# A change to a kernel

A Trainium2 kernel in Tile. Each change is traced through the code before it is run; then its result is given, and at the end why.

## The inputs

From the reference program:

~~~python
D_MODEL = 1024
BATCH = 1
SEQ = 1024
DEPTH = 2
N_MIXERS = 4
GROUP_WIDTH = D_MODEL // N_MIXERS
HEAD_DIM = 64
N_GROUP_HEADS = GROUP_WIDTH // HEAD_DIM
D_FF = 4 * D_MODEL
N_MOD = 6
RMS_EPS = 1e-6
NEG_INF = -1e30
ROPE_THETA = 500000.0
ROPE_DIM = HEAD_DIM // 4
CONV_WIDTH = 3
CMP_BLOCK = 32
CMP_STRIDE = 16
CMP_HIDDEN = 2 * HEAD_DIM
SLC_BLOCK = 64
N_SLC = 16
N_INIT_BLOCKS = 1
N_LOCAL_BLOCKS = 2
FORCE_BONUS = 1e4
WINDOW = 512
Q_BLOCK = 128
N_BRANCH = 3
GLA_DK = HEAD_DIM // 2
GLA_DV = HEAD_DIM
GLA_RANK = 16
GLA_TAU = 16.0
GLA_CHUNK = 64
GMLP_CHUNK = 128
GMLP_DIM = GROUP_WIDTH // N_GROUP_HEADS
SPLIT_SIZES = (
    GROUP_WIDTH, GROUP_WIDTH, GROUP_WIDTH,
    GROUP_WIDTH, 2 * N_BRANCH * HEAD_DIM, N_BRANCH * N_GROUP_HEADS,
    N_GROUP_HEADS * GLA_DK, N_GROUP_HEADS * GLA_DK,
    N_GROUP_HEADS * GLA_DV, N_GROUP_HEADS * GLA_DV, GLA_RANK,
    GROUP_WIDTH, GROUP_WIDTH,
)
D_IN_PROJ = sum(SPLIT_SIZES)
kernel_name = 'hybrid_parallel_group_block'
def setup_inputs(seed: int = 0) -> dict:
    key = jax.random.key(seed)
    ks = jax.random.split(key, 20)
    nrm = lambda k, shape, s: jax.random.normal(k, shape, jnp.float32) * s
    positions = (jax.random.randint(ks[2], (BATCH, 1), 0, SEQ, dtype=jnp.int32)
                 + jnp.arange(SEQ, dtype=jnp.int32)[None, :])
    return {
        'x': nrm(ks[0], (BATCH, SEQ, D_MODEL), 1.0),
        'c': nrm(ks[1], (BATCH, D_MODEL), 1.0),
        'positions': positions,
        'w_in': nrm(ks[3], (DEPTH, D_MODEL, D_IN_PROJ), D_MODEL ** -0.5),
        'conv_w': nrm(ks[4], (DEPTH, CONV_WIDTH, GROUP_WIDTH), CONV_WIDTH ** -0.5),
        'cmp_pos': nrm(ks[5], (DEPTH, 2, CMP_BLOCK, HEAD_DIM), 0.1),
        'cmp_w1': nrm(ks[6], (DEPTH, 2, CMP_BLOCK * HEAD_DIM, CMP_HIDDEN), (CMP_BLOCK * HEAD_DIM) ** -0.5),
        'cmp_w2': nrm(ks[7], (DEPTH, 2, CMP_HIDDEN, HEAD_DIM), CMP_HIDDEN ** -0.5),
        'gla_gate_w2': nrm(ks[8], (DEPTH, GLA_RANK, N_GROUP_HEADS * GLA_DK), GLA_RANK ** -0.5),
        'gla_gate_b': nrm(ks[9], (DEPTH, N_GROUP_HEADS * GLA_DK), 0.1),
        'gmlp_ws': nrm(ks[10], (DEPTH, N_GROUP_HEADS, GMLP_CHUNK, GMLP_CHUNK), 0.5 * GMLP_CHUNK ** -0.5),
        'gmlp_b': 1.0 + nrm(ks[11], (DEPTH, N_GROUP_HEADS, GMLP_CHUNK), 0.1),
        'grp_gain': 1.0 + nrm(ks[12], (DEPTH, D_MODEL), 0.1),
        'w_o': nrm(ks[13], (DEPTH, D_MODEL, D_MODEL), D_MODEL ** -0.5),
        'norm_g': 1.0 + nrm(ks[14], (DEPTH, 4, D_MODEL), 0.1),
        'w_mod': nrm(ks[15], (DEPTH, D_MODEL, N_MOD * D_MODEL), D_MODEL ** -0.5),
        'b_mod': nrm(ks[16], (DEPTH, N_MOD * D_MODEL), 0.02),
        'w_up': nrm(ks[17], (DEPTH, D_MODEL, D_FF), D_MODEL ** -0.5),
        'w_down': nrm(ks[18], (DEPTH, D_FF, D_MODEL), D_FF ** -0.5),
    }
def setup_inputs(seed=0):
    import zlib
    import numpy as np
    out = dict(_drawn_inputs(seed))
    spreads = {}
    factors = {'cmp_pos': 3.356}
    for name, (base, spread) in spreads.items():
        noise = np.random.default_rng([zlib.crc32(name.encode()), seed]).standard_normal(out[name].shape)
        drawn = base * np.exp(spread * noise) if base else spread * noise
        out[name] = __import__('jax').numpy.asarray(drawn.astype(out[name].dtype))
    for name, factor in factors.items():
        out[name] = (out[name] * factor).astype(out[name].dtype)
    return out
~~~

## The kernel

This version passes the check below. Parts that the changes do not touch are left out, as marked.

~~~python
from contextlib import ExitStack
import concourse.bass as bass
import concourse.tile as tile
from concourse import mybir
from concourse._compat import with_exitstack
F32 = mybir.dt.float32
F32R = mybir.dt.float32r
I32 = mybir.dt.int32
AF = mybir.ActivationFunctionType
ALU = mybir.AluOpType
AX = mybir.AxisListType.X
PSUM = bass.MemoryType.PSUM
DRAM = bass.MemoryType.DRAM
DEPTH = 2
T = 512
LATER = {(0, 0): 0, (0, 1): 800, (1, 0): 800, (1, 1): 800}
TT = ("mm", "mm", "t")
NEG = -1e30
EPS = 1e-6
G = 4
NGRP = 32 // G
SHUF = list(range(8, 16)) + list(range(8)) + list(range(16, 32))
TWO_PI = 6.283185307179586
MAGIC = 12582912.0
SIN_C = [1.0 / 6227020800, -1.0 / 39916800, 1.0 / 362880, -1.0 / 5040, 1.0 / 120, -1.0 / 6]
COS_C = [1.0 / 479001600, -1.0 / 3628800, 1.0 / 40320, -1.0 / 720, 1.0 / 24, -1.0 / 2]
# ... lines 27 to 30 left out
def trunk_kernel(ctx, tc, xT, c, pos, freq, sel, w_in, conv_w, cmp_pos, cmp_w1, cmp_w2,
# ... lines 32 to 35 left out
    V, A, P, PE = nc.vector, nc.scalar, nc.gpsimd, nc.tensor
    dma = nc.sync.dma_start
    def pool(name, bufs=1, **k):
        return ctx.enter_context(tc.tile_pool(name=name, bufs=bufs, **k))
    def region(name, side="left"):
        return tc.tile_pool(name=name, bufs=1, reuse_waits="tile", side=side)
    const = pool("const")
    hp = pool("h")
    work = pool("work")
    dram = pool("dram", space=DRAM)
    psum = pool("psum", space=PSUM)
    def ps(tag, shape=(128, 512)):
        return psum.tile(list(shape), F32, name="ps_" + tag, tag=tag,
                         bufs={"mm": 2, "ff": 2, "s": 2, "t": 1, "pv": 1}[tag])
    def nt():
        return work.tile([128, T], F32, name="nt", tag="nt", bufs=3)
    def otile():
        return work.tile([128, T], F32, name="of", tag="of", bufs=6)
    def htile():
        return hp.tile([128, T], F32R, name="h", tag="h", bufs=32)
    A.preload_act_table_set("natural_log_exp_and_others")
    ident = const.tile([128, 128], F32, name="ident")
    ones = const.tile([128, 128], F32, name="ones")
    bones = const.tile([128, 128], F32, name="bones")
    tri = const.tile([128, 128], F32, name="tri")
    cm = const.tile([128, 512], F32, name="cm")
    fm = const.tile([128, 128], F32, name="fm")
    cmpm = const.tile([128, 88], F32, name="cmpm")
    eps = const.tile([128, 1], F32, name="eps")
    V.memset(eps, EPS)
    V.memset(ones, 1.0)
    P.affine_select(out=ident, in_=ones, pattern=[[1, 128]], compare_op=ALU.is_equal,
                    fill=0.0, base=0, channel_multiplier=-1)
# ... lines 69 to 71 left out
    P.affine_select(out=tri, in_=bones, pattern=[[1, 128]], compare_op=ALU.is_ge,
                    fill=0.0, base=0, channel_multiplier=-1)
    V.memset(cm, 0.0)
    P.affine_select(out=fm, in_=cm[:, 0:128], pattern=[[1, 128]], compare_op=ALU.is_gt,
                    fill=NEG, base=0, channel_multiplier=-1)
    P.affine_select(out=cmpm, in_=cm[:, 0:88], pattern=[[-16, 88]], compare_op=ALU.is_ge,
                    fill=NEG, base=881, channel_multiplier=1)
    P.affine_select(out=cm[:, 384:512], in_=cm[:, 384:512], pattern=[[-1, 128]],
                    compare_op=ALU.is_ge, fill=NEG, base=0, channel_multiplier=1)
    par = []
    for l in range(DEPTH):
        d = {}
        for name, shape in (("ng", [128, 4, 8]), ("bmod", [128, 48]), ("conv", [128, 3, 2]),
                            ("gain", [128, 8]), ("mod", [128, 6, 8]),
                            ("A1", [128, 8]), ("G1", [128, 8]), ("A2", [128, 8]), ("G2", [128, 8])):
            d[name] = const.tile(shape, F32, name=f"{name}{l}")
        par.append(d)
    def load_params(l, names, load=dma):
        src = {"ng": norm_g, "bmod": b_mod, "conv": conv_w, "gain": gains}
        for n in names:
            load(out=par[l][n], in_=src[n][l])
    KS = const.tile([128, 1024], F32R, name="KS")
    KW = const.tile([128, 1024], F32R, name="KW")
    VS = const.tile([128, 8, 128], F32R, name="VS")
    VW = const.tile([128, 8, 128], F32R, name="VW")
    KC = const.tile([128, 2, 64], F32, name="KC")
    VC = const.tile([64, 128], F32R, name="VC")
    conv_halo = const.tile([128, 2, 2], F32, name="conv_halo")
    cmp_halo = const.tile([128, 2, 16], F32, name="cmp_halo")
    posb = [const.tile([128, 2, 1], F32, name=f"posb{l}") for l in range(DEPTH)]
    sel4 = const.tile([128, 32], F32, name="sel4")
    V.tensor_tensor(out=sel4, in0=ident[:, 0:32], in1=ident[:, 32:64], op=ALU.add)
    for q in (2, 3):
        V.tensor_tensor(out=sel4, in0=sel4, in1=ident[:, 32 * q:32 * q + 32], op=ALU.add)
    st_carry = const.tile([128, 64], F32, name="st_carry")
    V.memset(KC, 0.0)
    def sub(out, a, b):
        V.tensor_tensor(out=out, in0=a, in1=b, op=ALU.subtract)
    def mul(out, a, b, eng=V):
        eng.tensor_tensor(out=out, in0=a, in1=b, op=ALU.mult)
    def add(out, a, b, eng=V):
        eng.tensor_tensor(out=out, in0=a, in1=b, op=ALU.add)
    def stt(out, a, s, b, op0, op1):
        V.scalar_tensor_tensor(out=out, in0=a, scalar=s, in1=b, op0=op0, op1=op1)
    def load(tile, src):
        dma(out=tile, in_=src)
        return tile
    def logsig(out, x, tmp):
        A.activation(tmp, x, AF.Abs)
        A.activation(tmp, tmp, AF.Exp, scale=-1.0)
        A.activation(tmp, tmp, AF.Ln, bias=1.0)
        stt(out, x, 0.0, tmp, ALU.min, ALU.subtract)
    RAWB = {"a": 3, "f": 5, "b": 3}
    HLB = {"a": 4, "f": 6, "b": 4}
    lane_pool = {"a": work}
    def wraw(lane, src, shape):
        raw = lane_pool[lane].tile(shape, F32, name="raw_" + lane, tag="raw_" + lane, bufs=RAWB[lane])
        dma(out=raw, in_=src)
        return raw
    def wtile(lane, shape):
        return lane_pool[lane].tile(shape, F32R, name="w_" + lane, tag="w_" + lane, bufs=HLB[lane])
    def wunit(lane, src, shape):
        raw = wraw(lane, src, shape)
        hi = wtile(lane, shape)
        A.copy(hi, raw)
        lo = wtile(lane, shape)
        sub(lo, raw, hi.bitcast(F32))
        return hi, lo
    beside = {}
    def mm3(ps_ap, wh, wl, xh, xl, start, stop):
        PE.matmul(ps_ap, wh, xh, start=start, stop=False)
        PE.matmul(ps_ap, wh, xl, start=False, stop=False)
        PE.matmul(ps_ap, wl, xh, start=False, stop=stop)
    def gemm(ps_ap, lane, src, h, order=(0, 1, 2, 3, 4, 5, 6, 7)):
        for kh in (order[0] // 4, order[4] // 4):
            hi, lo = wunit(lane, src[:, 4 * kh:4 * kh + 4, :], [128, 4, 128])
            if lane in beside:
                next(beside[lane], None)
            for kk in order:
                if kk // 4 == kh:
                    k = kk % 4
                    mm3(ps_ap, hi[:, k, :], lo[:, k, :], h[kk][0], h[kk][1],
                        kk == order[0], kk == order[7])
    def rms_R(tiles, inv_n, pt="t", cs=slice(0, T), mk=nt):
        acc = mk()[:, cs]
        A.activation(acc, tiles[0][:, cs], AF.Square)
        for t in tiles[1:]:
            sq = mk()[:, cs]
            A.activation(sq, t[:, cs], AF.Square)
            add(acc, acc, sq)
        p = ps(pt)[:, cs]
        with tc.high_priority(offset=400):
            PE.matmul(p, ones, acc, start=True, stop=True)
            return rstd(p, inv_n, mk()[:, cs])
    def rstd(p, inv_n, R):
        A.activation(R, p, AF.Ln, bias=eps, scale=inv_n)
        A.activation(R, R, AF.Exp, scale=-0.5)
        return R
    def make_h(xt, R, Ac, shc):
        h = []
        for k in range(8):
            t = nt()
            stt(t, xt[k], Ac[:, k:k + 1], R, ALU.mult, ALU.mult)
            hi, lo = htile(), htile()
            A.activation(hi, t, AF.Identity, bias=shc[:, k:k + 1])
            stt(lo, t, shc[:, k:k + 1], hi.bitcast(F32), ALU.add, ALU.subtract)
            h.append((hi, lo))
        return h
    def group_out(y, pt, gain):
        R = rms_R(y, 1.0 / 256, pt)
        for k in range(2):
            stt(y[k], y[k], gain[:, k:k + 1], R, ALU.mult, ALU.mult)
        return y
    def split(t):
        hi, lo = htile(), htile()
        A.copy(hi, t)
        sub(lo, t, hi.bitcast(F32))
        return hi, lo
    def residual(y, Gc, R, xo, xnew, cs=slice(0, T)):
        for k in range(8):
            yk = y[k][:, cs]
            stt(yk, yk, Gc[:, k:k + 1], R, ALU.mult, ALU.mult)
            add(yk, yk, xo(k)[:, cs])
            dma(out=xnew[:, k, cs], in_=yk)
    cond = const.tile([128, 1024], F32, name="cond")
    def mod_dot(l, j, k, mk, acc):
        raw = mk(w_mod[l, 8 * j + k], [128, 1024])
        V.tensor_tensor_reduce(out=raw, in0=raw, in1=cond, scale=1.0, scalar=0.0,
                               op0=ALU.mult, op1=ALU.add, accum_out=acc)
    def mod_half(l, j, k, mk):
        mp = work.tile([128, 2], F32, name="mp", tag="mp", bufs=4)
        for kh in range(2):
            raw = mk(w_mod[l, 8 * j + k, :, kh * T:kh * T + T], [128, T])
            V.tensor_tensor_reduce(out=raw, in0=raw, in1=cond[:, kh * T:kh * T + T], scale=1.0, scalar=0.0,
                                   op0=ALU.mult, op1=ALU.add, accum_out=mp[:, kh:kh + 1])
        stt(par[l]["mod"][:, j, k:k + 1], mp[:, 0:1], mp[:, 1:2], par[l]["bmod"][:, 8 * j + k:8 * j + k + 1],
            ALU.add, ALU.add)
    def mod_scale(l, j, ks):
        d = par[l]
        m = d["mod"][:, j, ks]
        if j in (1, 4):
            stt(d["A1" if j == 1 else "A2"][:, ks], m, 1.0, d["ng"][:, 0 if j == 1 else 2, ks],
                ALU.add, ALU.mult)
        if j in (2, 5):
            mul(d["G1" if j == 2 else "G2"][:, ks], m, d["ng"][:, 1 if j == 2 else 3, ks])
    EARLY = (10, 17, 18, 19, 20, 21)
    def start():
        d = par[0]
        early = {}
        with region("kw", "right") as kw, region("rp") as rp, region("su") as su:
            def mk(src, shape):
                t = su.tile(shape, F32, name="mw", tag="mw", bufs=6)
                dma(out=t, in_=src)
                return t
            def wload(n, kh):
                raw = kw.tile([128, 4, 128], F32, name="raw_k", tag="raw_k", bufs=6)
                dma(out=raw, in_=w_in[0, n, :, 4 * kh:4 * kh + 4, :])
                return raw
            def wsplit(raw):
                hi, lo = (hp.tile([128, 4, 128], F32R, name="w_k", tag="h", bufs=32) for _ in range(2))
                A.copy(hi, raw)
                P.tensor_tensor(out=lo, in0=raw, in1=hi.bitcast(F32), op=ALU.subtract)
                return hi, lo
            def mload(k):
                return [mk(w_mod[0, 8 * j + k], [128, 1024]) for j in (0, 1)]
            halves = [slice(hf * T, hf * T + T) for hf in range(2)]
            for c_ in halves:
                dma(out=cond[:, c_], in_=c[:, c_].to_broadcast([128, T]))
            load_params(0, ("ng", "bmod"), P.dma_start)
            small = rope_loads(rp)
            mws = {0: mload(0)}
            xt = load_x(0)
            raws = [wload(n, 0) for n in EARLY]
            mws[1] = mload(1)
            for c_ in halves:
                t1, t2 = (su.tile([128, T], F32, name="ct", tag="ct", bufs=4) for _ in range(2))
                logsig(t2, cond[:, c_], t1)
                A.activation(t2, t2, AF.Exp)
                mul(cond[:, c_], cond[:, c_], t2)
            p = ps("t")
            for k in range(8):
                sq = nt()
                A.activation(sq, xt[k], AF.Square)
                PE.matmul(p, ones, sq, start=k == 0, stop=k == 7)
            R = rstd(p, 1.0 / 1024, su.tile([128, T], F32, name="R0"))
            ws = {n: wsplit(r) for n, r in zip(EARLY, raws)}
            for k in range(8):
                mul(xt[k], xt[k], R, eng=P)
            bm = d["bmod"].rearrange("p (j k) -> p j k", k=8)
            hs = []
            for k in range(8):
                ma = work.tile([128, 2, 1], F32, name="ma", tag="ma", bufs=4)
                for j, raw in enumerate(mws.pop(k)):
                    V.tensor_tensor_reduce(out=raw, in0=raw, in1=cond, scale=1.0, scalar=0.0,
                                           op0=ALU.mult, op1=ALU.add, accum_out=ma[:, j, :])
                add(d["mod"][:, 0:2, k:k + 1], ma, bm[:, 0:2, k:k + 1])
                mod_scale(0, 1, slice(k, k + 1))
                if k + 2 < 8:
                    mws[k + 2] = mload(k + 2)
                if k == 1:
                    raws = [wload(n, 1) for n in EARLY]
                t = nt()
                A.activation(t, xt[k], AF.Identity, scale=d["A1"][:, k:k + 1], bias=d["mod"][:, 0, k:k + 1])
                hs.append(split(t))
                for i, n in enumerate(EARLY):
                    if k == 0:
                        early[n] = ps(("mm", "mm", "ff", "ff", "s", "s")[i])
                    hi, lo = ws[n]
                    mm3(early[n], hi[:, k % 4, :], lo[:, k % 4, :], hs[k][0], hs[k][1], k == 0, k == 7)
                if k == 3:
                    ws = {n: wsplit(r) for n, r in zip(EARLY, raws)}
            rope_tables(rp, *small)
        load_params(0, ("conv", "gain"), P.dma_start)
        load_params(1, ("ng", "bmod", "conv", "gain"), P.dma_start)
        return hs, early
    def mods_now(l, js, lane):
        for j in js:
            for k in range(8):
                mod_half(l, j, k, lambda src, shape: wraw(lane, src, shape))
                if k == 7:
                    mod_scale(l, j, slice(0, 8))
                yield
    def mods_steps(todo, skip):
        for _ in range(skip):
            yield
        for l, j in todo:
            for k in range(8):
                mod_half(l, j, k, lambda src, shape: wraw("f", src, shape))
                if k == 7:
                    mod_scale(l, j, slice(0, 8))
                yield
    cosd = dram.tile([2, 128, T], F32, name="cosd")
    sind = dram.tile([2, 128, T], F32, name="sind")
    def rope_loads(rp):
        fr = rp.tile([128, 1, 8], F32, name="fr")
        P.dma_start(out=fr, in_=freq.unsqueeze(0).to_broadcast([128, 1, 8]))
        sl = rp.tile([17, 256], F32, name="sl")
        P.dma_start(out=sl, in_=sel)
        pi = rp.tile([128, 8, 1], I32, name="pi")
        P.dma_start(out=pi, in_=pos.unsqueeze(2))
        return fr, sl, pi
    def rope_tables(rp, fr, sl, pi):
        if True:
            def tk(n):
                return rp.tile([128, 8, 8], F32, name=n)
            pf = rp.tile([128, 8, 1], F32, name="pf")
            V.tensor_copy(pf, pi)
            a, n, x2, sn, cs = tk("a"), tk("n"), tk("x2"), tk("sn"), tk("cs")
            mul(a, pf.to_broadcast([128, 8, 8]), fr.to_broadcast([128, 8, 8]))
            V.tensor_scalar(out=n, in0=a, scalar1=1.0 / TWO_PI, scalar2=MAGIC,
                            op0=ALU.mult, op1=ALU.add)
            V.tensor_scalar(out=n, in0=n, scalar1=MAGIC, scalar2=None, op0=ALU.subtract)
            for cc in (C1, C2, C3):
                stt(a, n, -cc, a, ALU.mult, ALU.add)
            V.tensor_scalar(out=a, in0=a, scalar1=0.5, scalar2=None, op0=ALU.mult)
            mul(x2, a, a)
            for p, co in ((sn, SIN_C), (cs, COS_C)):
                V.tensor_scalar(out=p, in0=x2, scalar1=co[0], scalar2=None, op0=ALU.mult)
                for cc in co[1:]:
                    stt(p, p, cc, x2, ALU.add, ALU.mult)
            stt(sn, sn, 1.0, a, ALU.add, ALU.mult)
            V.tensor_scalar(out=cs, in0=cs, scalar1=1.0, scalar2=None, op0=ALU.add)
            sc = rp.tile([128, 8, 17], F32, name="sc")
            stt(sc[:, :, 0:8], sn, 2.0, cs, ALU.mult, ALU.mult)
            stt(n, sn, -2.0, sn, ALU.mult, ALU.mult)
            V.tensor_scalar(out=sc[:, :, 8:16], in0=n, scalar1=1.0, scalar2=None, op0=ALU.add)
            V.memset(sc[:, :, 16:17], 1.0)
            for hf in range(2):
                tp = ps("t", (17, 4, 128))
                for j in range(4):
                    PE.transpose(tp[:, j, :], sc[:, 4 * hf + j, :], ident)
                st = nt()[0:17]
                A.copy(st.rearrange("p (j t) -> p j t", j=4), tp)
                for w, dst in ((0, cosd), (128, sind)):
                    p = ps("pv")
                    PE.matmul(p, sl[:, w:w + 128], st, start=True, stop=True)
                    o = otile()
                    A.copy(o, p)
                    dma(out=dst[hf], in_=o)
    CONV0, GMLP0, GLA0, NSA0 = 0, 6, 10, 17
    def conv_part(l, hf, h, rg, lane, st_):
        d = par[l]
        y = []
        for k in range(2):
            p = ps("mm")
            gemm(p, lane, w_in[l, CONV0 + 3 * k], h)
            ah = rg.tile([128, T], F32, name="ah", tag="ah", bufs=2)
            A.copy(ah, p)
            p = ps("mm")
            gemm(p, lane, w_in[l, CONV0 + 3 * k + 1], h)
            z = rg.tile([128, T + 2], F32, name="z", tag="z", bufs=2)
            if hf == 0:
                V.memset(z[:, 0:2], 0.0)
            else:
                V.tensor_copy(z[:, 0:2], conv_halo[:, k, :])
            mul(z[:, 2:T + 2], p, ah)
            if hf == 0:
                V.tensor_copy(conv_halo[:, k, :], z[:, T:T + 2])
# ... lines 370 to 373 left out
            stt(yk, z[:, 2:T + 2], d["conv"][:, 2, k:k + 1], yk, ALU.mult, ALU.add)
            p = ps("mm")
            gemm(p, lane, w_in[l, CONV0 + 3 * k + 2], h)
            mul(yk, yk, p)
            y.append(yk)
        return group_out(y, st_[1], d["gain"][:, 0:2])
    def gmlp_part(l, hf, h, rg, lane, st_):
        d = par[l]
        wsT = rg.tile([128, 4, 128], F32, name="wsT")
        dma(out=wsT, in_=gmlp_ws[l])
        P.affine_select(out=wsT, in_=wsT, pattern=[[0, 4], [1, 128]], compare_op=ALU.is_ge,
                        fill=0.0, base=0, channel_multiplier=-1)
        bg = rg.tile([128, 2, 128], F32, name="bg")
        for g in range(4):
            r0 = 64 * (g % 2)
            dma(out=bg[r0:r0 + 64, g // 2, :], in_=gmlp_b[l, g:g + 1].to_broadcast([64, 128]))
        us = []
        xms = []
        for k in range(2):
            p = ps("mm")
            gemm(p, lane, w_in[l, GMLP0 + k], h)
            vf = rg.tile([128, T], F32, name="vf", tag="gv", bufs=3)
            A.copy(vf, p)
# ... lines 397 to 399 left out
            mean = rg.tile([128, 8, 1], F32, name="mean", bufs=2)
            V.reduce_sum(out=mean, in_=vt, axis=AX)
            V.tensor_scalar(out=mean, in0=mean, scalar1=1.0 / 64, scalar2=None, op0=ALU.mult)
            xm = rg.tile([128, 8, 64], F32, name="xm", tag="gx", bufs=2)
            sub(xm, vt, mean.to_broadcast([128, 8, 64]))
            sq = rg.tile([128, 8, 64], F32, name="sq", tag="gv", bufs=3)
            A.activation(sq, xm, AF.Square)
            var = rg.tile([128, 8, 1], F32, name="var", bufs=2)
# ... lines 408 to 421 left out
            p = ps("mm")
# ... lines 423 to 426 left out
    def gate_part(l, hf, h, gr, rg, lane, early={}):
        p = early.get(GLA0)
        if p is None:
            p = ps("mm")
            gemm(p, lane, w_in[l, GLA0], h)
        lrT = rg.tile([32, T], F32, name="lrT")
        V.memset(lrT, 1.0)
        A.copy(lrT[0:16], p[0:16])
        gates = gr.tile([128, 4, 12], F32, name="gates")
        gtmp = gr.tile([128, 4, 12], F32, name="gtmp")
# ... lines 437 to 444 left out
    def gla_part(l, hf, h, rg, lane, st_, lrT):
        d = par[l]
        def gt(shape=(128, T)):
            return rg.tile(list(shape), F32, name="g", tag="g", bufs=10)
        def inproj(k):
            p = ps("mm")
            gemm(p, lane, w_in[l, GLA0 + k], h)
            return p
        w2g = rg.tile([17, 128], F32, name="w2g")
        dma(out=w2g[0:16], in_=gla_w2[l])
        dma(out=w2g[16:17], in_=gla_b[l:l + 1])
# ... lines 456 to 465 left out
        dec = rg.tile([128, 8, 1], F32, name="dec")
# ... lines 467 to 471 left out
        A.activation(lq, p, AF.Copy, scale=32.0 ** -0.5)
# ... lines 473 to 482 left out
        A.activation(k3, k3, AF.Exp, scale=1.0 / 16)
# ... lines 484 to 486 left out
        A.activation(q2, q2, AF.Exp, scale=1.0 / 16)
# ... lines 488 to 503 left out
        for r in range(2):
            kp = ps(st_[1], (128, 4, 64))
            for j in range(4):
                for hh in range(4):
                    PE.matmul(kp[32 * hh:32 * hh + 32, j, :],
                              k3t[64 * r:64 * r + 64, j, 32 * hh:32 * hh + 32],
                              vtm[hh // 2][64 * r:64 * r + 64, j, 64 * (hh % 2):64 * (hh % 2) + 64],
                              start=True, stop=True, tile_position=(64 * r, 32 * hh))
            A.copy(kv.rearrange("p (j r) t -> p j r t", r=2)[:, :, r, :], kp)
        st = rg.tile([128, 9, 64], F32, name="st")
        if hf == 0:
            V.memset(st[:, 0, :], 0.0)
        else:
            V.tensor_copy(st[:, 0, :], st_carry)
        for n in range(8):
# ... lines 519 to 522 left out
        for k in range(2):
# ... lines 524 to 526 left out
            A.activation(gk, gk, AF.Exp)
            mul(gk, gk, p)
            sgs.append(gk)
        osb = [q1, k1]
# ... lines 531 to 535 left out
        for j in range(4):
# ... lines 537 to 541 left out
            att = ps(st_[0], (128, 4, 128))
            PE.matmul(att, k1[:, 128 * j:128 * j + 128], qx, start=True, stop=True)
            for r in range(2):
                rs = slice(64 * r, 64 * r + 64)
# ... lines 546 to 549 left out
            for k in range(2):
                for hh in (2 * k, 2 * k + 1):
                    r0 = 64 * (hh % 2)
                    PE.matmul(o[r0:r0 + 64, k, :], vtm[k][:, j, r0:r0 + 64], am[:, hh, :],
                              start=True, stop=False)
                for r in range(2):
                    PE.matmul(o[:, k, 64 * r:64 * r + 64], sb[:, r, k, :],
                              q2[:, 128 * j + 64 * r:128 * j + 64 * r + 64],
                              start=False, stop=(r == 1))
            for k in range(2):
                A.copy(osb[k][:, 128 * j:128 * j + 128], o[:, k, :])
        y = []
        for k in range(2):
            sq = otile()
            A.activation(sq, osb[k], AF.Square)
            p = ps(st_[1])
            PE.matmul(p, bones, sq, start=True, stop=True)
            A.activation(sq, p, AF.Ln, bias=eps, scale=1.0 / 64)
            A.activation(sq, sq, AF.Exp, scale=-0.5)
            mul(sq, sq, osb[k])
            mul(sq, sq, sgs[k])
            y.append(sq)
        return group_out(y, st_[1], d["gain"][:, 4:6])
    def nsa_part(l, hf, h, rg, gates, early={}):
        d = par[l]
        ns = 32 * (hf + 1)
        def pt(shape=(128, T)):
            return rg.tile(list(shape), F32, name="p", tag="P", bufs=3)
        def bt(shape=(128, T)):
            return hp.tile(list(shape), F32, name="bp", tag="h", bufs=32)
        def small(shape=(128, 4, 2)):
            return rg.tile(list(shape), F32, name="sm", tag="sm", bufs=16)
        def inproj(k):
            p = early.get(NSA0 + k)
            if p is None:
                p = ps("mm")
                gemm(p, "a", w_in[l, NSA0 + k], h)
            return p
        w2c = wraw("a", cmp_w2[l], [128, 2, 64])
        p = inproj(0)
        kvt = rg.tile([128, 2, 528], F32, name="kvt")
        if hf == 0:
            V.memset(kvt[:, :, 0:16], 0.0)
        else:
            V.tensor_copy(kvt[:, :, 0:16], cmp_halo)
        V.memset(kvt[64:128, :, 527:528], 0.0)
        for jj in range(2):
            A.copy(kvt[0:64, jj, 16:528], p[64 * jj:64 * jj + 64])
            V.tensor_copy(kvt[64:128, jj, 15:527], p[64 * jj:64 * jj + 64])
        if hf == 0:
            V.tensor_copy(cmp_halo, kvt[:, :, 512:528])
        cos, sin = (rg.tile([128, T], F32, name="cs", tag="q", bufs=4) for _ in range(2))
        dma(out=cos, in_=cosd[hf])
        dma(out=sin, in_=sind[hf])
        def rope(dst, src):
            sw, u = pt(), pt()
            V.stream_shuffle(out=sw, in_=src, mask=SHUF)
            mul(sw, sw, sin, eng=P)
            mul(u, src, cos, eng=P)
            add(dst, sw, u)
        p = inproj(1)
# ... lines 611 to 613 left out
        tk = slice(hf * T, hf * T + T)
        V.tensor_copy(KS[0:64, tk], ks[0:64])
        sub(KS[64:128, tk], ks[0:64], KS[0:64, tk].bitcast(F32))
        V.tensor_copy(KW[64:128, tk], ks[64:128])
        sub(KW[0:64, tk], ks[64:128], KW[64:128, tk].bitcast(F32))
        p = inproj(2)
        vf = pt()
        A.copy(vf, p)
        vt = ps("t", (128, 4, 128))
        for j in range(4):
            PE.transpose(vt[:, j, :], vf[:, 128 * j:128 * j + 128], ident)
        js = slice(4 * hf, 4 * hf + 4)
        for dst, c0 in ((VS, 0), (VW, 64)):
            A.copy(dst[:, js, 0:64], vt[:, :, c0:c0 + 64])
            sub(dst[:, js, 64:128], vt[:, :, c0:c0 + 64], dst[:, js, 0:64].bitcast(F32))
        qs = rg.tile([128, 2, T], F32, name="qs")
        qr = rg.tile([128, 2, T], F32, name="qr")
        for k in range(2):
            p = inproj(3 + k)
            A.activation(qs[:, k, :], p, AF.Copy, scale=0.125)
            rope(qr[:, k, :], qs[:, k, :])
        def compress():
            k5 = kvt.rearrange("p j (a s) -> p j a s", s=16)
            ws = []
            for jj in range(2):
                for q in range(4):
                    w = bt((128, 4, 128))
                    dma(out=w, in_=cmp_w1[l, jj, :, 4 * q:4 * q + 4, :])
                    ws.append(w)
            def partial(col):
                hid = ps("mm", (128, 2, 128))
                for jj in range(2):
                    for i in range(16):
                        c = i % 4
                        PE.matmul(hid[32 * c:32 * c + 32, jj, :], col(jj, i), ws[4 * jj + i // 4][:, i % 4, :],
                                  start=i < 4, stop=i >= 12, tile_position=(0, 32 * c))
                hs = pt((128, 2, 128))
                A.copy(hs, hid)
                return hs
            hx = partial(lambda jj, i: k5[:, jj, i // 8:i // 8 + 32, 2 * (i % 8)])
            hp_ = ps("mm", (128, 2, 32))
            for jj in range(2):
                PE.matmul(hp_[:, jj, :], hx[:, jj, :], sel4, start=True, stop=True)
            if hf == 0:
                pos2 = pt((128, 2, 64))
                V.memset(pos2, 0.0)
                for jj in range(2):
                    rows = slice(64 * jj, 64 * jj + 64)
                    dma(out=pos2[0:64, jj, 0:32], in_=cmp_pos[l, rows, :])
                    dma(out=pos2[64:128, jj, 0:31], in_=cmp_pos[l, rows, 1:32])
                hb = partial(lambda jj, i: pos2[:, jj, 2 * i:2 * i + 32])
                pb = ps("mm", (128, 2, 2))
                for jj in range(2):
                    PE.matmul(pb[:, jj, :], hb[:, jj, :], sel4[:, 0:2], start=True, stop=True)
                A.copy(posb[l], pb[:, :, 0:1])
            hs = pt((128, 2, 32))
            add(hs, hp_, posb[l].to_broadcast([128, 2, 32]))
            act = pt((128, 2, 32))
            logsig(act, hs, pt((128, 2, 32)))
            A.activation(act, act, AF.Exp)
            mul(hs, hs, act)
            kc = ps("mm", (128, 2, 64))
            for r in range(2):
                PE.matmul(kc[64 * r:64 * r + 64, 0, 0:32], w2c[:, 0, :], hs[:, 0, :],
                          start=True, stop=True)
            for r in range(2):
                rs = slice(64 * r, 64 * r + 64)
                A.copy(KC[rs, r, 32 * hf:32 * hf + 32], kc[rs, 0, 0:32])
            vc = ps("mm", (128, 64))
            hr = slice(32 * hf, 32 * hf + 32)
            PE.matmul(vc[hr, :], hs[:, 1, :], w2c[:, 1, :], start=True, stop=True,
                      tile_position=(0, 32 * hf))
            A.copy(VC[hr, 0:64], vc[hr, :])
            sub(VC[hr, 64:128], vc[hr, :], VC[hr, 0:64].bitcast(F32))
        compress()
        yN = qs
        for j in range(4):
            i = 4 * hf + j
            tj = slice(128 * j, 128 * j + 128)
            qh = rg.tile([128, 4, 128], F32R, name="qh", tag="q", bufs=4)
            ql = rg.tile([128, 4, 128], F32R, name="ql", tag="q", bufs=4)
            for r in range(2):
                rs = slice(64 * r, 64 * r + 64)
                hv = qh.rearrange("p (k r) t -> p k r t", r=2)[:, :, r, :]
                lv = ql.rearrange("p (k r) t -> p k r t", r=2)[:, :, r, :]
                ro = slice(64 - 64 * r, 128 - 64 * r)
                V.tensor_copy(hv[rs], qr[rs, :, tj])
                sub(lv[rs], qr[rs, :, tj], hv[rs].bitcast(F32))
                for v in (hv, lv):
                    dma(out=v[ro].bitcast(F32), in_=v[rs].bitcast(F32))
            pv = ps("pv", (128, 4, 128))
            first = [True]
            tt = [0]
            TG = ("t",) if (l, hf) == (0, 0) else TT
            def attend(cols, kn, vst, last, h0=0, nh=4):
                tt[0] += 1
                tp = ps(TG[tt[0] % len(TG)], (128, nh, 128))
                for hh in range(nh):
                    PE.transpose(tp[0:kn, hh, :], cols(h0 + hh), ident)
                th = wtile("a", [128, nh, 128])
                A.copy(th[0:kn], tp[0:kn])
                tl = wtile("a", [128, nh, 128])
                sub(tl[0:kn], tp[0:kn], th[0:kn].bitcast(F32))
                PE.matmul(pv[:, h0:h0 + nh, :], vst, th[0:kn], start=first[0], stop=False)
                PE.matmul(pv[:, h0:h0 + nh, :], vst, tl[0:kn], start=False, stop=last)
                first[0] = False
            def weights(L, gate, nm=None):
                nh = L.shape[1]
                s = small((128, nh, 2))
                if nm is not None:
                    mt = small((128, nh, 1))
                    V.tensor_tensor(out=mt, in0=nm[:, :, 0:1], in1=nm[:, :, 1:2], op=ALU.min)
                    f = small((128, nh, 2))
                    sub(f, mt.to_broadcast([128, nh, 2]), nm)
                    A.activation(f, f, AF.Exp)
                    mul(L, L, f)
                    lt = small((128, nh, 1))
                    add(lt, L[:, :, 0:1], L[:, :, 1:2])
                else:
                    lt = L[:, :, 0:1]
                rl = small((128, nh, 1))
                V.reciprocal(out=rl, in_=lt)
                if nm is not None:
                    mul(rl, rl, gate)
                    mul(s, f, rl.to_broadcast([128, nh, 2]))
                else:
                    mul(s[:, :, 0:1], rl, gate)
                return s
            def gate(bi):
                return gates[:, j, :].rearrange("p (h b) -> p h b", b=3)[:, :, bi:bi + 1]
            def branch(bi, KX, VX, pieces, far, h0, nh, last):
                two = far or len(pieces) == 2
                NM, L = small((128, nh, 2)), small((128, nh, 2))
                tiles = {}
                for pi, (k0, kn) in enumerate(pieces):
                    w = 128 * kn
                    diag = k0 + kn == i + 1
                    for hh in range(nh):
                        sp = ps("s")
                        PE.matmul(sp[:, 0:w], qh[:, h0 + hh, :], KX[:, 128 * k0:128 * k0 + w],
                                  start=True, stop=False)
                        PE.matmul(sp[:, 0:w], ql[:, h0 + hh, :], KX[:, 128 * k0:128 * k0 + w],
                                  start=False, stop=True)
                        pp = bt()
                        nmh = NM[:, hh, pi:pi + 1]
                        if diag:
# ... lines 760 to 762 left out
                            A.activation(pp[:, 0:w], pp[:, 0:w], AF.Exp, scale=-1.0, bias=nmh,
                                         accum_out=L[:, hh, pi:pi + 1])
                        else:
                            V.reduce_max(out=nmh, in_=sp[:, 0:w], axis=AX, negate=True)
                            A.activation(pp[:, 0:w], sp[:, 0:w], AF.Exp, bias=nmh,
                                         accum_out=L[:, hh, pi:pi + 1])
                        tiles[pi, hh] = pp
                if far:
                    sp = ps("s", (128, nh, 128))
                    kx = KX[:, 128 * (i - 4):128 * (i - 3)]
                    for hh in range(nh):
                        PE.matmul(sp[:, hh, :], qh[:, h0 + hh, :], kx, start=True, stop=False)
                        PE.matmul(sp[:, hh, :], ql[:, h0 + hh, :], kx, start=False, stop=True)
                    pf = bt((128, nh, 128))
                    add(pf, sp, fm.unsqueeze(1).to_broadcast([128, nh, 128]))
                    V.reduce_max(out=NM[:, :, 1:2], in_=pf, axis=AX, negate=True)
                    for hh in range(nh):
                        A.activation(pf[:, hh, :], pf[:, hh, :], AF.Exp, bias=NM[:, hh, 1:2],
                                     accum_out=L[:, hh, 1:2])
                s = weights(L, gate(bi)[:, h0:h0 + nh], NM if two else None)
                for (pi, hh), pp in tiles.items():
                    w = 128 * pieces[pi][1]
                    if hh % 2:
                        V.tensor_scalar(out=pp[:, 0:w], in0=pp[:, 0:w], scalar1=s[:, hh, pi:pi + 1],
                                        scalar2=None, op0=ALU.mult)
                    else:
                        A.activation(pp[:, 0:w], pp[:, 0:w], AF.Copy, scale=s[:, hh, pi:pi + 1])
                if far:
                    mul(pf, pf, s[:, :, 1:2].to_broadcast([128, nh, 128]))
                    attend(lambda hh: pf[:, hh - h0, :], 128, VX[:, i - 4, :], False, h0, nh)
                for pi, (k0, kn) in enumerate(pieces):
                    for kk in range(kn):
                        attend(lambda hh: tiles[pi, hh - h0][:, 128 * kk:128 * kk + 128], 128,
                               VX[:, k0 + kk, :], last and k0 + kk == i, h0, nh)
            if i < 4:
                branch(1, KS, VS, [(0, i + 1)], False, 0, 4, False)
            else:
                branch(1, KS, VS, [(0, 4), (4, i - 3)], False, 0, 4, False)
            branch(2, KW, VW, [(max(0, i - 3), min(i + 1, 4))], i >= 4, 0, 4, False)
            sp = ps("s", (128, 4, 64))
            for k in range(2):
                PE.matmul(sp[:, 2 * k:2 * k + 2, 0:ns], qs[:, k, tj], KC[:, :, 0:ns],
                          start=True, stop=True)
            pc = pt((128, 4, 64))
            add(pc[:, :, 0:ns], sp[:, :, 0:ns], cmpm[:, 56 - 8 * i:56 - 8 * i + ns].unsqueeze(1).to_broadcast([128, 4, ns]))
# ... lines 808 to 811 left out
            L = small()
# ... lines 813 to 825 left out
    xa = [dram.tile([2, 128, 8, T], F32, name=f"xa{l}") for l in range(DEPTH)]
    xb = dram.tile([2, 128, 8, T], F32, name="xb")
    h2 = {}
    def ytile():
        return work.tile([128, T], F32, name="y", tag="y", bufs=8)
    def norm(l, hf, xt):
        d = par[l]
        R = rms_R(xt, 1.0 / 1024)
        return make_h(xt, R, d["A1"], d["mod"][:, 0, :])
    def mix(l, hf, h, between=None, early={}):
# ... lines 836 to 865 left out
        with region("wo", "right" if opening else "left") as rg:
            y = []
            for o in range(8):
                p = ps("mm")
                gemm(p, "a", w_o[l, o], outs, (6, 7, 4, 5, 2, 3, 0, 1) if opening else range(8))
                yo = rg.tile([128, T], F32, name="yo", tag="yo", bufs=8)
# ... lines 872 to 875 left out
            with tc.high_priority(offset=-LATER[l, hf]):
                R = rms_R(y, 1.0 / 1024)
                residual(y, d["G1"], R,
                         lambda k: load(rg.tile([128, T], F32, name="xo", tag="xo", bufs=8 if opening else 4),
                                        (xT[hf] if l == 0 else xb[hf])[:, k, :]), xa[l][hf])
                R = rms_R(y, 1.0 / 1024)
# ... lines 882 to 885 left out
    def ff(l, hf, todo=()):
        if not todo:
            return ff_body(l, hf, None)
        steps = mods_steps(todo, 5 if hf == 0 else 20)
        y = ff_body(l, hf, lambda: next(steps, None))
        assert next(steps, 0) == 0
        return y
    def ff_body(l, hf, step):
# ... lines 894 to 896 left out
        hid = {}
        ffp = lane_pool["f"]
        def up(n):
            p = ps("ff")
            gemm(p, "f", w_up[l, n], h)
            r = ffp.tile([128, T], F32, name="r", tag="r", bufs=1)
            A.activation(r, p, AF.Relu)
            A.activation(r, r, AF.Square)
            hi = ffp.tile([128, T], F32R, name="hid", tag="hid", bufs=8)
            A.copy(hi, r)
            lo = ffp.tile([128, T], F32R, name="hid", tag="hid", bufs=8)
# ... lines 908 to 911 left out
        def wlast(n):
            raw = wraw("f", w_down[l, NGRP - 1, n], [128, G, 128])
            hi, lo = (hp.tile([128, G, 128], F32R, name="wl", tag="h", bufs=32) for _ in range(2))
            A.copy(hi, raw)
            sub(lo, raw, hi.bitcast(F32))
            return hi, lo
        def down(g, cs=slice(0, T), ws=None, yo=None):
            for n in range(8):
                hi, lo = ws[n] if ws else wunit("f", w_down[l, g, n], [128, G, 128])
# ... lines 921 to 935 left out
        def spare():
            return hp.tile([128, T], F32, name="sp", tag="h", bufs=32)
        xo = [load(spare(), xa[l][hf][:, k, :]) for k in range(8)] if last else None
        def finish(cs, R, xo, o):
            residual(y, d["G2"], R, xo, o, cs)
# ... lines 941 to 948 left out
        ws = [wlast(n) for n in range(8)] if last else None
# ... lines 950 to 956 left out
        with region("fin") as rg:
            down(NGRP - 1, yo=lambda: rg.tile([128, T], F32, name="yf", tag="yf", bufs=8))
            R = rms_R(y, 1.0 / 1024)
            finish(slice(0, T), R,
                   lambda k: load(rg.tile([128, T], F32, name="xo", tag="xo", bufs=4), xa[l][hf][:, k, :]),
                   xb[hf] if l + 1 < DEPTH else out[hf])
            return norm(l + 1, hf, y) if l + 1 < DEPTH else None
    def load_x(hf):
        xt = []
        for k in range(8):
            t = ytile()
            dma(out=t, in_=xT[hf, :, k, :])
            xt.append(t)
        return xt
    wbs = ExitStack()
    lane_pool["b"] = wbs.enter_context(region("wb", "right"))
    h, early = start()
    xt = load_x(1)
# ... lines 975 to 1006 left out
def _lay(inputs):
    import numpy as np
    g = {k: np.asarray(v) for k, v in inputs.items()}
    D = DEPTH
# ... lines 1011 to 1043 left out
def kernel(**inputs):
# ... lines 1045 to 1051 left out
    for name, a in _lay(inputs).items():
        a = _np.ascontiguousarray(a)
        arrays[f"in_{name}_dram"] = a
        args.append(nc.dram_tensor(f"in_{name}_dram", a.shape, _mybir.dt.from_np(a.dtype), kind="ExternalInput").ap())
    args.append(nc.dram_tensor("out_0_dram", (2, 128, 8, 512), F32, kind="ExternalOutput").ap())
# ... lines 1057 to 1062 left out
~~~

## The check

Each version is built for the chip and then run in the instruction-level simulator with its race detector on. The run must end, and the outputs must be finite and agree with the reference within bounds. A version can fail by a data race, a semaphore race, a deadlock, NaN or inf, wrong values, a read of memory that it has not written, or a refusal by the build. The simulator fills memory that was never written with NaN and refuses most reads of bytes that still belong to an earlier tile. Tile gives a tile its slot at its first write; tiles of one tag take their slots in the order in which the code first writes them, while other ready work may be reordered; a deadlock over slots is found when the kernel is built.

## Change 1, to the kernel above

~~~diff
--- before.py
+++ after.py
@@ -223,14 +223,18 @@
                 t = su.tile(shape, F32, name="mw", tag="mw", bufs=6)
                 dma(out=t, in_=src)
                 return t
-            def wload(n, kh):
+            def wload(n):
                 raw = kw.tile([128, 4, 128], F32, name="raw_k", tag="raw_k", bufs=6)
-                dma(out=raw, in_=w_in[0, n, :, 4 * kh:4 * kh + 4, :])
+                dma(out=raw, in_=w_in[0, n, :, 0:4, :])
                 return raw
-            def wsplit(raw):
-                hi, lo = (hp.tile([128, 4, 128], F32R, name="w_k", tag="h", bufs=32) for _ in range(2))
-                A.copy(hi, raw)
-                P.tensor_tensor(out=lo, in0=raw, in1=hi.bitcast(F32), op=ALU.subtract)
+            def wlate(n):
+                lo = hp.tile([128, 4, 128], F32R, name="w_k", tag="h", bufs=32)
+                dma(out=lo.bitcast(F32), in_=w_in[0, n, :, 4:8, :])
+                return lo
+            def wsplit(lo):
+                hi = hp.tile([128, 4, 128], F32R, name="w_k", tag="h", bufs=32)
+                A.copy(hi, lo.bitcast(F32))
+                sub(lo, lo.bitcast(F32), hi.bitcast(F32))
                 return hi, lo
             def mload(k):
                 return [mk(w_mod[0, 8 * j + k], [128, 1024]) for j in (0, 1)]
@@ -241,8 +245,10 @@
             small = rope_loads(rp)
             mws = {0: mload(0)}
             xt = load_x(0)
-            raws = [wload(n, 0) for n in EARLY]
+            raws = [wload(n) for n in EARLY]
             mws[1] = mload(1)
+            mws[2] = mload(2)
+            late = [wlate(n) for n in EARLY]
             for c_ in halves:
                 t1, t2 = (su.tile([128, T], F32, name="ct", tag="ct", bufs=4) for _ in range(2))
                 logsig(t2, cond[:, c_], t1)
@@ -254,9 +260,6 @@
                 A.activation(sq, xt[k], AF.Square)
                 PE.matmul(p, ones, sq, start=k == 0, stop=k == 7)
             R = rstd(p, 1.0 / 1024, su.tile([128, T], F32, name="R0"))
-            ws = {n: wsplit(r) for n, r in zip(EARLY, raws)}
-            for k in range(8):
-                mul(xt[k], xt[k], R, eng=P)
             bm = d["bmod"].rearrange("p (j k) -> p j k", k=8)
             hs = []
             for k in range(8):
@@ -266,20 +269,22 @@
                                            op0=ALU.mult, op1=ALU.add, accum_out=ma[:, j, :])
                 add(d["mod"][:, 0:2, k:k + 1], ma, bm[:, 0:2, k:k + 1])
                 mod_scale(0, 1, slice(k, k + 1))
-                if k + 2 < 8:
-                    mws[k + 2] = mload(k + 2)
-                if k == 1:
-                    raws = [wload(n, 1) for n in EARLY]
-                t = nt()
+                if k + 3 < 8:
+                    mws[k + 3] = mload(k + 3)
+                mul(xt[k], xt[k], R)
+                t = su.tile([128, T], F32, name="ct", tag="ct", bufs=4)
                 A.activation(t, xt[k], AF.Identity, scale=d["A1"][:, k:k + 1], bias=d["mod"][:, 0, k:k + 1])
                 hs.append(split(t))
                 for i, n in enumerate(EARLY):
                     if k == 0:
                         early[n] = ps(("mm", "mm", "ff", "ff", "s", "s")[i])
-                    hi, lo = ws[n]
-                    mm3(early[n], hi[:, k % 4, :], lo[:, k % 4, :], hs[k][0], hs[k][1], k == 0, k == 7)
-                if k == 3:
-                    ws = {n: wsplit(r) for n, r in zip(EARLY, raws)}
+                    if k < 4:
+                        PE.matmul(early[n], raws[i][:, k, :], t, start=k == 0, stop=False)
+                    else:
+                        hi, lo = late[i]
+                        mm3(early[n], hi[:, k - 4, :], lo[:, k - 4, :], hs[k][0], hs[k][1], False, k == 7)
+                if k == 1:
+                    late = [wsplit(r) for r in late]
             rope_tables(rp, *small)
         load_params(0, ("conv", "gain"), P.dma_start)
         load_params(1, ("ng", "bmod", "conv", "gain"), P.dma_start)
@@ -632,6 +637,7 @@
             p = inproj(3 + k)
             A.activation(qs[:, k, :], p, AF.Copy, scale=0.125)
             rope(qr[:, k, :], qs[:, k, :])
+        CT = "pv" if (l, hf) == (0, 0) else "mm"
         def compress():
             k5 = kvt.rearrange("p j (a s) -> p j a s", s=16)
             ws = []
@@ -641,7 +647,7 @@
                     dma(out=w, in_=cmp_w1[l, jj, :, 4 * q:4 * q + 4, :])
                     ws.append(w)
             def partial(col):
-                hid = ps("mm", (128, 2, 128))
+                hid = ps(CT, (128, 2, 128))
                 for jj in range(2):
                     for i in range(16):
                         c = i % 4
@@ -651,7 +657,7 @@
                 A.copy(hs, hid)
                 return hs
             hx = partial(lambda jj, i: k5[:, jj, i // 8:i // 8 + 32, 2 * (i % 8)])
-            hp_ = ps("mm", (128, 2, 32))
+            hp_ = ps(CT, (128, 2, 32))
             for jj in range(2):
                 PE.matmul(hp_[:, jj, :], hx[:, jj, :], sel4, start=True, stop=True)
             if hf == 0:
@@ -662,7 +668,7 @@
                     dma(out=pos2[0:64, jj, 0:32], in_=cmp_pos[l, rows, :])
                     dma(out=pos2[64:128, jj, 0:31], in_=cmp_pos[l, rows, 1:32])
                 hb = partial(lambda jj, i: pos2[:, jj, 2 * i:2 * i + 32])
-                pb = ps("mm", (128, 2, 2))
+                pb = ps(CT, (128, 2, 2))
                 for jj in range(2):
                     PE.matmul(pb[:, jj, :], hb[:, jj, :], sel4[:, 0:2], start=True, stop=True)
                 A.copy(posb[l], pb[:, :, 0:1])
@@ -672,14 +678,14 @@
             logsig(act, hs, pt((128, 2, 32)))
             A.activation(act, act, AF.Exp)
             mul(hs, hs, act)
-            kc = ps("mm", (128, 2, 64))
+            kc = ps(CT, (128, 2, 64))
             for r in range(2):
                 PE.matmul(kc[64 * r:64 * r + 64, 0, 0:32], w2c[:, 0, :], hs[:, 0, :],
                           start=True, stop=True)
             for r in range(2):
                 rs = slice(64 * r, 64 * r + 64)
                 A.copy(KC[rs, r, 32 * hf:32 * hf + 32], kc[rs, 0, 0:32])
-            vc = ps("mm", (128, 64))
+            vc = ps(CT, (128, 64))
             hr = slice(32 * hf, 32 * hf + 32)
             PE.matmul(vc[hr, :], hs[:, 1, :], w2c[:, 1, :], start=True, stop=True,
                       tile_position=(0, 32 * hf))
~~~

### Trace

1. Diff in order.
 - `wload(n)`: loads only chunks 0:4 of `w_in[0, n]` into `raw_k` (region `kw`, bufs 6).
 - `wlate(n)`: new; allocates an `h`-tag tile (bufs 32) as F32R and DMAs chunks 4:8 into it through a F32 bitcast.
 - `wsplit(lo)`: takes that tile, writes `hi` by `A.copy`, then subtracts in place with `sub` on Vector, replacing the GpSimd subtract.
 - Loads: `mws[2]` is now loaded up front (tag `mw`, bufs 6), and `late` is built.
 - Removed: the first `wsplit` round, and the eight GpSimd `mul(xt[k], xt[k], R)`.
 - Loop: prefetch distance 3; `mul` on Vector; `t` moves from tag `nt` to tag `ct` (bufs 4); for k < 4 a plain F32 matmul of `raws[i][:, k, :]` with `t`; for k ≥ 4 `mm3` with `late`; `late` is split at k == 1.
 - `CT`: for (l, hf) = (0, 0) `compress` takes PSUM tag `pv` in place of `mm`, for `hid`, `hp_`, `pb`, `kc` and `vc`.

2. Tag `mw`. Each `mload` takes two tiles of [128, 1024]; three loads fill exactly the 6 slots. At k=0 `mws.pop(0)` feeds two `tensor_tensor_reduce` calls, after which `mload(3)` is written; k=4 loads 7; k=5 fails `k + 3 < 8`. Every load reuses the pair that its own trip has just read. `pop(7)` finds what k=4 loaded. No slot waits on a later instruction.

3. Tag `h`. First writes in code order: 6 `late` tiles, 2 for k=0, 2 for k=1, 6 `hi` tiles at the end of k=1, then 12 for k=2..7: 28 in all, within 32. Each is at most 512 × 4 = 2048 bytes per partition, the size of `htile`. No wait arises inside `start`.

4. Is the DMA into an F32R tile followed by an in-place subtract sound? `A.copy(hi, lo.bitcast(F32))` reads the loaded chunk; `sub(lo, lo.bitcast(F32), hi.bitcast(F32))` reads `lo` and `hi` and writes `lo`. Input and output coincide at identical offsets, and `tensor_tensor` has two SBUF inputs with no split of one stream into halves, so each element is read before its own write. Tile orders the DMA, the copy and the subtract by their accesses to the tile. The passing code already DMAs into `qh` and `ql` through the same bitcast before F32R matmuls. The values are hi = rounded w, lo = w − hi, as before.

5. Indices of the matmuls. k=0: `raws[0][:, 0, :]` is chunk 0, `start=True`. k=3: `raws[i][:, 3, :]`, start False. k=4: `hi[:, 0, :]` is chunk 4 since `wlate` loaded 4:8, start False. k=7: `hi[:, 3, :]`, and `mm3` stops on its last matmul. `late[i]` follows `EARLY` order through `enumerate`, as does `raws[i]`. The first four chunks use F32 on both operands, the rest F32R on both; no single matmul mixes them. Both write fp32 into a bank that only that group holds, so the bits set by the first matmul make the rest add.

6. Tag `ct`. The silu stage takes four [128, 512] tiles; each is last read by the `mul` into `cond` or by `logsig`. `t` at k=0 reuses the first; its readers are `split` and six matmuls, all of which precede the fifth `t`. Those matmuls need `raws`, loaded once in six slots and never replaced. Closed.

7. Vector `mul(xt[k], xt[k], R)`: all eight squares read `xt` before `R` exists, and `R` depends on them, so no square sees a scaled tile. `t` reads `xt[k]` after that trip's `mul`. `A1` and `mod[:, 0, k]` for the same k are written just above.

8. Tag `pv` now. The slot table in `ps` gives `"pv": 1`, so one bank. Before `compress`, the users printed are the `p = ps("pv")` tiles in `rope_tables`, each freed by `A.copy(o, p)`. The first `pv` tile in `compress` is `hid` of `hx`, freed by `A.copy(hs, hid)`. Next `hp_` takes the bank at its first matmul.

9. Who frees `hp_`? Its only reader is `add(hs, hp_, posb[l].to_broadcast([128, 2, 32]))`. Between its matmuls and that add stands, for `hf == 0`, `hb = partial(...)`, which writes another `hid = ps(CT, ...)`, then `pb = ps(CT, ...)`, then `A.copy(posb[l], pb[:, :, 0:1])`. Can the second `hid` get a bank? With `mm` it could: two banks, `hp_` in one and `hid` then `pb` in turn in the other. With `pv` there is one, held by `hp_`.

10. Can reordering help? The add reads `posb[0]`, whose writer printed is the copy from `pb`. `pb` needs `hb`; `hb` needs the second `hid`; that `hid` needs the release of `hp_`, which needs the add. Writing the second `hid` before `hp_` is excluded, because tiles of one tag are first written in code order and `hp_`'s matmuls come first. The cycle is hp_ release → add → posb copy → pb → hb → hid slot → hp_ release, and nothing in it depends on timing.

11. Is the case reached? `CT` is `pv` exactly when (l, hf) = (0, 0), which makes `hf == 0` true. The call inside `mix` is left out, but `start` computes `early` entries 17 to 21 for layer 0 half 0, which `nsa_part` consumes as `NSA0 + k`. For the other (l, hf) pairs `CT` is `mm` and the old order stands.

12. The later `kc` and `vc` in `compress`: each would be copied out before the next is written, so they would fit one bank. `pv = ps("pv", (128, 4, 128))` in the query loop comes after `compress()`. Neither adds a fault.

13. Weighing: the `start` rewrite closes on slots, indices and values. The single-bank cycle through `hp_` and `posb[0]` is certain on every schedule and is expected when slots are assigned, during the build, before any simulated access. The remaining doubt is some unseen builder rule refusing the F32/F32R accumulation group earlier. The forecast is a deadlock over the `pv` slot.

Verdict before the run: it deadlocks (chance of passing: 3 in 100).

### Result

The version deadlocked.

~~~text
DeadlockException: Deadlock detected!
Tile raw_a_2716 (needed by I-2717, InstDMACopy from kernel.py::129) is waiting for a slot of tag 'raw_a' (without tag= or offset=, a tile's tag is its name) of pool 'work' (bufs=3); all of that tag's slots are held by raw_a_2677, raw_a_2695, raw_a_609.
Tile ps_pv_722 (needed by I-723, InstMatmult from kernel.py::654) is waiting for a slot of tag 'pv' of pool 'psum' (bufs=1); all of that tag's slots are held by ps_pv_713.
Tile qh_1254 (needed by I-1256, InstTensorCopy from kernel.py::706) is waiting for a slot of tag 'q' of pool 'ns' (bufs=4); all of that tag's slots are held by qh_1074, qh_916, ql_1075, ql_917.
If the tiles on a line above must be live at the same time, raise bufs= for their tag or give some of them another tag.
  line 1063, in kernel: with _tile.TileContext(nc) as tc:
~~~

## Trying a fix

Steps 9 and 10 found this: ps_pv_722, wanted by the matmul at kernel.py::654, is the second `hid`; ps_pv_713 is `hp_`. The repair must finish `posb[l]` before `hp_` takes the only `pv` bank, so the `hx` lines move below its copy.

~~~diff
--- before.py
+++ after.py
@@ -657,8 +657,4 @@
                 A.copy(hs, hid)
                 return hs
-            hx = partial(lambda jj, i: k5[:, jj, i // 8:i // 8 + 32, 2 * (i % 8)])
-            hp_ = ps(CT, (128, 2, 32))
-            for jj in range(2):
-                PE.matmul(hp_[:, jj, :], hx[:, jj, :], sel4, start=True, stop=True)
             if hf == 0:
                 pos2 = pt((128, 2, 64))
@@ -673,4 +669,8 @@
                     PE.matmul(pb[:, jj, :], hb[:, jj, :], sel4[:, 0:2], start=True, stop=True)
                 A.copy(posb[l], pb[:, :, 0:1])
+            hx = partial(lambda jj, i: k5[:, jj, i // 8:i // 8 + 32, 2 * (i % 8)])
+            hp_ = ps(CT, (128, 2, 32))
+            for jj in range(2):
+                PE.matmul(hp_[:, jj, :], hx[:, jj, :], sel4, start=True, stop=True)
             hs = pt((128, 2, 32))
             add(hs, hp_, posb[l].to_broadcast([128, 2, 32]))
~~~

Each `pv` tile of `compress` is now read out before the next is first written, and `add` finds `posb[0]` ready. The three slots of tag `P` still rotate: `hs`, `act` and the temporary follow `pos2`, `hb` and `hx`, all finished by then. The values do not change. The risk left is a user of `pv` on an omitted line, or a fault in the rewritten `start` that the deadlock hid; both look small. Chance of passing: 87 in 100.

The patched version was refused by the build.

~~~text
DOES NOT COMPILE: [INTERNAL_ERROR] [NCC_INLA001] Unhandled exception with message: === BIR verification failed ===
Reason: Instruction output is consumed by FP32r matmult I-384 but is not rounded to FP32r
Instruction: I-199
Opcode: DMACopy
Instruction Source: (DMACopy: I-199)Source Kernel "kernel:"File "kernel.py",line 232
Output index: 0
Argument AP:
Access Pattern: [[512,128],[1,512]]
Offset: 0
Memory Location: {w_k_198}@SB<0,45024>(128x2048)#Internal DebugInfo: <w_k_198||[128, 4, 128]>
[cut]
~~~

### A second try, on top of the first

The first fault is gone: no deadlock is reported, and the build now refuses what it hid in `start`. Step 4 passed this form wrongly. I-199, at line 232, is the DMACopy of `wlate`; it puts unrounded `w_in` into w_k_198, an F32R tile, and FP32r matmult I-384 reads that tile. The later in-place `sub` does not excuse the DMA. The DMAs into `qh` and `ql` differ: they copy between the halves of one tile, while this one loads the kernel input `w_in`. The message is cut after its first frames. The repair must give the load an F32 tile that no F32R matmul reads, with `hi` and `lo` in two tiles of their own, as the old `wsplit` had. Tag `h` can hold all three kinds, as `bt` shows, so the early load stays. All six `late` tiles come from this one helper.

~~~diff
--- before.py
+++ after.py
@@ -229,11 +229,11 @@
                 return raw
             def wlate(n):
-                lo = hp.tile([128, 4, 128], F32R, name="w_k", tag="h", bufs=32)
-                dma(out=lo.bitcast(F32), in_=w_in[0, n, :, 4:8, :])
-                return lo
-            def wsplit(lo):
-                hi = hp.tile([128, 4, 128], F32R, name="w_k", tag="h", bufs=32)
-                A.copy(hi, lo.bitcast(F32))
-                sub(lo, lo.bitcast(F32), hi.bitcast(F32))
+                raw = hp.tile([128, 4, 128], F32, name="raw_l", tag="h", bufs=32)
+                dma(out=raw, in_=w_in[0, n, :, 4:8, :])
+                return raw
+            def wsplit(raw):
+                hi, lo = (hp.tile([128, 4, 128], F32R, name="w_k", tag="h", bufs=32) for _ in range(2))
+                A.copy(hi, raw)
+                sub(lo, raw, hi.bitcast(F32))
                 return hi, lo
             def mload(k):
~~~

Every writer of a tile read by an F32R matmul now rounds. Tag `h` gets 6 + 4 + 12 + 12 = 34 first writes in `start` against 32 slots, so the last two wait. The six raw tiles are released by the `sub` calls of k == 1, which need nothing later, so no cycle forms, and 28 tiles stay live. What remains is a fault that the refusal hid, in the mixed F32 and F32R groups or on omitted lines. Chance of passing: 88 in 100.

The patched version passed the check.

The run confirms both hunks together: the orders in `compress` and the F32 load build and give right values; nothing ran on a chip. The patch cures the cycle. It gives up the in-place `lo` and an `hx` that need not wait for the `pos2` loads; putting only `hp_` back under `mm` would also break the cycle by the code, but it was not tried. "Every writer of a tile read by an F32R matmul now rounds" is too wide: the DMAs into `qh` and `ql` copy rounded values.

## Why change 1 failed

Tiles of one tag keep code order in their first writes, and a slot is free only after its tile's last access, here a read. Before the change two `mm` banks let `hid` and `pb` alternate beside `hp_`, which hid the late reader. The waits on `raw_a` and `q` are likely downstream.

The second fault has its own rule: the build refuses an FP32r matmul when a DMA of a kernel input writes its operand's tile through an F32 bitcast, even if a later instruction overwrites the bytes. The DMAs into `qh` and `ql`, which copy rounded data between the halves of one tile, are accepted. The old `wsplit` was protected because its raw tile was plain F32 in `raw_k` and both F32R tiles were written by compute instructions.

On a chip. The build stops while the instructions are being ordered, so no program exists and nothing reaches a chip.

The trace in hindsight. The forecast of a deadlock was right, and steps 9 and 10 decided it. That the holder is `hp_` follows from the count of ids: its two matmuls, the tile `pos2`, its memset and four DMAs fill 714 to 721. Step 11 leaned on the left-out `mix` for the call; the result settles that it is reached.

Step 4 fell short. Its order of the copy and the subtract holds, but its comparison with `qh` and `ql` missed that those DMAs copy between the halves of one tile while this one loads the kernel input `w_in`, and the build refused the load. The deadlock came first and hid this. The in-place subtract never ran, since the patched version has a separate `raw` tile. Step 3's 28 `h` tiles in `start` were right for the failing version; the patched version first writes 34. Step 13's doubt about the F32 and F32R group is lifted, since the patched version keeps that group and passed.

To carry over. When PSUM tiles move to a tag with fewer slots, list which of them are live at once: a tile with any reader that waits on a later tile of that tag needs a slot beside that later tile, or must be written after it. Before loading a kernel input into a tile that an F32R matmul reads, ask whether the load itself rounds to FP32r: a DMA through an F32 bitcast does not, and a later overwrite does not count.
